# A change to a kernel

A Trainium2 kernel in Tile. Each change is traced through the code before it is run; then its result is given, and at the end why.

## The inputs

From the reference program:

~~~python
D_MODEL = 1024
BATCH = 1
SEQ = 256
DEPTH = 2
HEAD_DIM = 64
D_MIX = D_MODEL
D_FF = 2752
EPS = 1e-6
NEG_INF = -1e30
BLOCK = 128
CONV_CH = D_MODEL // 2
CONV_WIDTH = 31
SWA_Q_HEADS = (D_MIX - CONV_CH) // HEAD_DIM
SWA_KV_HEADS = 2
SWA_GROUP = SWA_Q_HEADS // SWA_KV_HEADS
SWA_WINDOW = 128
EVEN_IN = 2 * CONV_CH + (SWA_Q_HEADS + 2 * SWA_KV_HEADS) * HEAD_DIM
DIL_HEADS = 8
DIL_PAIRS = ((128, 1), (512, 4), (2048, 16))
POOL_CH = D_MIX - DIL_HEADS * HEAD_DIM
POOL_SIZES = (2, 4, 8, 16)
POOL_GROUP = POOL_CH // len(POOL_SIZES)
ODD_IN = 3 * DIL_HEADS * HEAD_DIM + POOL_CH
N_EVEN = (DEPTH + 1) // 2
N_ODD = DEPTH // 2
CTX_LEN = 256
GRID_W = 64
ROPE_THETA = 10000.0
NEG_INF_2 = -1e30
NA_HEADS = 8
NA_WIN_H = 8
NA_WIN_W = 16
DIFF_HEADS = 4
DIFF_QK_DIM = 64
DIFF_V_DIM = 128
DENSE_BLOCK = 128
SWA_Q_HEADS_2 = 16
SWA_KV_HEADS_2 = 4
SWA_BLOCK = 128
PEER_HEADS = 8
PEER_NKEYS = 128
PEER_EXPERTS = PEER_NKEYS * PEER_NKEYS
PEER_QDIM = 256
PEER_TOPK = 16
def setup_inputs(seed=0):
    out = dict(first_inputs(seed))
    for name, value in second_inputs(seed + 1).items():
        if name != "x":
            out[name + "_2"] = value
    return out
def setup_inputs(seed=0):
    import zlib
    import numpy as np
    out = dict(_drawn_inputs(seed))
    spreads = {}
    factors = {'ev_conv_b': 2.997,
     'ev_ln_b': 5.692,
     'ev_q_norm_g': 7.985,
     'ev_k_norm_g': 8.0,
     'ev_sinks': 8.0,
     'od_q_norm_g': 8.0,
     'od_k_norm_g': 8.0,
     'b_mod_2': 3.36,
     'norm1_g_2': 7.694,
     'norm2_g_2': 5.63,
     'na_rpb_2': 8.0,
     'diff_lambda_2': 6.382,
     'diff_subln_g_2': 7.201,
     'swa_sink_2': 8.0}
    for name, (base, spread) in spreads.items():
        noise = np.random.default_rng([zlib.crc32(name.encode()), seed]).standard_normal(out[name].shape)
        drawn = base * np.exp(spread * noise) if base else spread * noise
        out[name] = __import__('jax').numpy.asarray(drawn.astype(out[name].dtype))
    for name, factor in factors.items():
        out[name] = (out[name] * factor).astype(out[name].dtype)
    return out
~~~

## The kernel

This version passes the check below. Parts that the changes do not touch are left out, as marked.

~~~python
import numpy as np
import concourse.bass as bass
import concourse.tile as tile
from concourse import mybir
F = mybir.dt.float32
R = mybir.dt.float32r
I32 = mybir.dt.int32
U32 = mybir.dt.uint32
AF = mybir.ActivationFunctionType
OP = mybir.AluOpType
AX = mybir.AxisListType
PSUM = bass.MemoryType.PSUM
D, S, P, KD = 1024, 256, 128, 8
FF = 2752
FT = (FF + P - 1) // P
EPS = 1e-6
NEG = -1e30
BIG = 3e38
LAM0 = 0.8 - 0.6
NE = 16384
RING0, RING1 = 32, 64
BG = 1000000
ROWS = 2
def _pm(v):
    v = np.asarray(v)
    return np.moveaxis(v.reshape(-1, P), -1, 0)
def _mt(w):
    k, n = w.shape
    return w.reshape(k // P, P, n // P, P).transpose(1, 2, 0, 3).reshape(P, -1)
def _rt(w):
    k, n = w.shape
    return w.reshape(k // P, P, n).transpose(1, 0, 2).reshape(P, -1)
def _pair_cols(w, nh):
    k = w.shape[0]
    return w.reshape(k, 2, nh // 2, 64).transpose(0, 2, 1, 3).reshape(k, nh * 64)
def _gqa_cols(w):
    k = w.shape[0]
    return w.reshape(k, 2, 2, 4, 64).transpose(0, 1, 3, 2, 4).reshape(k, 1024)
VEC = {}
def _vecs(i):
    cols, at = [], 0
    def put(name, a):
        nonlocal at
        a = np.ascontiguousarray(a).reshape(P, -1)
        VEC[name] = (at, a.shape[1])
        at += a.shape[1]
        cols.append(a)
    put("norm_g", _pm(i["norm_g"]))
    put("norm1", _pm(i["norm1_g_2"]))
# ... lines 50 to 62 left out
CON = {}
def _consts():
    cols, at = [], 0
    def put(name, a):
        nonlocal at
        a = np.asarray(a, np.float32).reshape(P, -1)
        CON[name] = (at, a.shape[1])
        at += a.shape[1]
        cols.append(a)
    p = np.arange(P)
    put("ident", np.eye(P))
# ... lines 74 to 92 left out
    put("iota16", np.tile(np.arange(16), (P, 1)))
    put("iota", np.tile(p, (P, 1)))
    return np.concatenate(cols, axis=1)
MSK = ("ev", "odm", "odc", "win")
def _masks():
    d = np.arange(S)[:, None] - np.arange(S)[None, :]
    ev = np.where((d >= 0) & (d < 128), 0.0, NEG)
    c = (((d >= 0) & (d <= 128)) * 1.0 + ((d >= 0) & (d % 4 == 0)) + ((d >= 0) & (d % 16 == 0)))
    odm = np.where(c > 0, 0.0, NEG)
    win = np.where(np.abs(d) <= 128, 0.0, NEG)
    m = np.stack([ev, odm, c, win])
    m = m.reshape(4, 2, P, S).transpose(2, 0, 1, 3).reshape(P, -1)
    cnt = np.stack([1.0 / np.minimum(np.arange(1, S + 1), w) for w in (2, 4, 8, 16)])
    cnt = np.broadcast_to(cnt.reshape(1, -1), (P, 4 * S))
    return np.concatenate([m, cnt], axis=1).astype(np.float32)
def _na_bias(rpb):
    t = np.arange(S)
    r, c = t // 64, t % 64
    cs = np.clip(c - 8, 0, 48)
    dr = r[None, :] - r[:, None] + 7
    dc = c[None, :] - c[:, None] + 15
    ok = (c[None, :] >= cs[:, None]) & (c[None, :] < cs[:, None] + 16)
    b = np.where(ok[None], rpb[:, dr, np.clip(dc, 0, 30)], np.float32(NEG)).astype(rpb.dtype)
    return b.reshape(8, 2, P, S).transpose(2, 0, 1, 3).reshape(P, -1)
def prep(i):
# ... lines 118 to 141 left out
    a["plw"] = i["od_pool_w"][0].transpose(1, 0, 2).reshape(P, -1)
    w = i["w_in_even_2"][0]
    a["e2w"] = np.concatenate([_mt(w[:, :1024]), _rt(w[:, 1024:1536]), _mt(w[:, 1536:2560]), _rt(w[:, 2560:])], axis=1)
    a["e2o"] = _mt(i["w_out_even_2"][0])
    w = i["w_in_odd_2"][0]
    a["o2w"] = np.concatenate([_mt(_gqa_cols(w[:, :1024])), _mt(w[:, 1024:1280]), _rt(w[:, 1280:])], axis=1)
    a["o2o"] = _mt(_gqa_cols(i["w_out_odd_2"][0].T).T)
    a["wmod"] = i["w_mod_2"].reshape(2 * D, 6 * D)
    a["wq"] = np.concatenate([_mt(x) for x in i["peer_wq_2"]])
    k = i["peer_keys_2"]
    a["keys"] = k.reshape(2, 16, P, P).transpose(0, 3, 1, 2).reshape(2 * P, -1)
    a["pu"] = i["peer_u_2"][0]
    a["ut"] = i["peer_u_2"].reshape(2, P, P, KD, P).transpose(0, 4, 2, 3, 1).reshape(2 * P, -1)
    a["pv"] = i["peer_v_2"].reshape(2 * NE, D)
    return {n: np.ascontiguousarray(x) for n, x in a.items()}
class Chain:
    def __init__(self, name, ppool, ps, dma):
        self.name, self.ppool, self.ps, self.dma = name, ppool, ps, dma
        self.cls = {}
    def use(self, pool, **bufs):
        for c, n in bufs.items():
            self.cls[c.strip("_")] = (pool, n)
        return self
class Kern:
    def __init__(self, tc, ap, out, dbg=None):
        self.tc, self.nc, self.ap, self.out, self.dbg = tc, tc.nc, ap, out, dbg or {}
        self.n = 0
    def nm(self, s):
        self.n += 1
        return f"{s}{self.n}"
    def tap(self, name, ap):
        if name in self.dbg:
            self.nc.sync.dma_start(self.dbg[name], ap)
    def const(self, shape, dt=F, name=None):
        return self.cpool.tile(shape, dt, name=name or self.nm("c"))
    def t(self, ch, cls, shape, dt=F):
        n = int(np.prod(shape[1:]))
        lim = {"8": 2048, "4": 1024, "2": 512, "1": 256, "u": 288, "s": 16, "r": 1024, "k": 1024, "x": 1024, "g": 128, "H": 1024, "L": 1024, "a": 256}[cls]
        assert n <= lim, (cls, shape)
        pool, bufs = ch.cls[cls]
        tl = pool.tile([P, lim], dt, name=self.nm(ch.name + cls), tag=ch.name + cls, bufs=bufs)
        v = tl[:, :n]
        if len(shape) == 3:
            v = v.rearrange("p (a b) -> p a b", a=shape[1])
        elif len(shape) == 4:
            v = v.rearrange("p (a b c) -> p a b c", a=shape[1], b=shape[2])
        return v
    def t8(self, ch, dt=F):
        if "8" in ch.cls:
            v = self.t(ch, "8", [P, KD, S], dt)
            return [v[:, k, :] for k in range(KD)]
        v = [self.t(ch, "4", [P, 4, S], dt) for _ in range(2)]
        return [v[k // 4][:, k % 4, :] for k in range(KD)]
    def p(self, ch, n=512):
        tl = ch.ppool.tile([P, 512], F, name=self.nm(ch.name + "p"), tag=ch.name + "p", bufs=ch.ps)
        return tl[:, :n]
    def vec(self, name, i=0, n=1):
        at, _ = VEC[name]
        return self.vt[:, at + i:at + i + n]
    def con(self, name):
        at, n = CON[name]
        return self.ct[:, at:at + n]
    def wt(self, ch, src, rows=P):
        nc = self.nc
        n = src.shape[-1]
        raw = self.t(ch, "r", [P, 1024])
        L = self.t(ch, "L", [P, 1024], R)
        H = self.t(ch, "H", [P, 1024], R)
        f = raw[:rows, :n]
        ch.dma.dma_start(f, src)
        nc.scalar.copy(H[:rows, :n], f)
        nc.vector.tensor_tensor(out=L[:rows, :n], in0=f, in1=H[:rows, :n].bitcast(F), op=OP.subtract)
        return H, L
    def mm3(self, out, w, x, first=True, last=True, skip=False):
        (wh, wl), (xh, xl) = w, x
        mm = self.nc.tensor.matmul
        mm(out, wh, xh, start=first, stop=False, skip_group_check=skip)
        mm(out, wh, xl, start=False, stop=False, skip_group_check=skip)
        mm(out, wl, xh, start=False, stop=last, skip_group_check=skip)
    def split(self, src, H, L, eng=None):
        self.nc.scalar.copy(H, src)
        self.nc.vector.tensor_tensor(out=L, in0=src, in1=H.bitcast(F), op=OP.subtract)
    def mtiles(self, ch, w, ms, x, evac, col0=0, kd=KD):
        xH, xL = x
        ms = list(ms)
        for i in range(0, len(ms), 2):
            grp = ms[i:i + 2]
            ps = self.p(ch)
            for j, m in enumerate(grp):
                c = col0 + m * kd * P
                H, L = self.wt(ch, w[:, c:c + kd * P])
                o = ps[:, j * S:(j + 1) * S]
                for k in range(kd):
                    sl = slice(k * P, (k + 1) * P)
                    self.mm3(o, (H[:, sl], L[:, sl]), (xH[k], xL[k]), k == 0, k == kd - 1)
            for j, m in enumerate(grp):
                evac(m, ps[:, j * S:(j + 1) * S])
    def rtiles(self, ch, w, col0, n, x, evac):
        xH, xL = x
        per = 1024 // n
        pss = [self.p(ch) for _ in range(2)]
        for i in range(KD // per):
            c = col0 + i * 1024
            H, L = self.wt(ch, w[:, c:c + 1024])
            for tt in range(2):
                ts = slice(tt * P, (tt + 1) * P)
                for j in range(per):
                    k = i * per + j
                    sl = slice(j * n, (j + 1) * n)
                    o = pss[tt][:, :n]
                    mm = self.nc.tensor.matmul
                    mm(o, xH[k][:, ts], H[:, sl], start=k == 0, stop=False)
                    mm(o, xL[k][:, ts], H[:, sl], start=False, stop=False)
                    mm(o, xH[k][:, ts], L[:, sl], start=False, stop=k == KD - 1)
        for tt in range(2):
            evac(tt, pss[tt][:, :n])
    def rstd(self, ch, ps, scale):
        nc = self.nc
        n = ps.shape[-1]
        v, r, q = (self.t(ch, "1", [P, n]) for _ in range(3))
        nc.scalar.activation(r, ps, AF.Abs_reciprocal_sqrt, bias=self.eps, scale=scale)
        nc.scalar.activation(v, ps, AF.Identity, bias=self.eps, scale=scale)
        nc.scalar.activation(q, r, AF.Square)
        nc.vector.scalar_tensor_tensor(out=v, in0=v, scalar=-0.5, in1=q, op0=OP.mult, op1=OP.mult)
        nc.vector.scalar_tensor_tensor(out=r, in0=v, scalar=1.5, in1=r, op0=OP.add, op1=OP.mult)
        return r
    def sumsq(self, ch, srcs, w):
        ps = self.p(ch, S)
        for i, s in enumerate(srcs):
            q = self.t(ch, "1", [P, S])
            self.nc.scalar.activation(q, s, AF.Square)
            self.nc.tensor.matmul(ps, w, q, start=i == 0, stop=i == len(srcs) - 1)
        return ps
    def norm(self, ch, x, a, sh=None, keep=False):
        nc = self.nc
        r = self.rstd(ch, self.sumsq(ch, [x[:, k, :] for k in range(KD)], self.con("ones")), 1.0 / D)
        H, L = self.t8(ch, R), self.t8(ch, R)
        h = self.t8(ch) if keep else None
        for k in range(KD):
            t = h[k] if keep else self.t(ch, "1", [P, S])
            nc.vector.scalar_tensor_tensor(out=t, in0=x[:, k, :], scalar=a[:, k:k + 1], in1=r, op0=OP.mult, op1=OP.mult)
            if sh is not None:
                nc.scalar.activation(t, t, AF.Identity, bias=sh[:, k:k + 1])
            self.split(t, H[k], L[k])
        return (H, L, h) if keep else (H, L)
    def axpy(self, x, ps, s):
        self.nc.vector.scalar_tensor_tensor(out=x, in0=ps, scalar=s, in1=x, op0=OP.mult, op1=OP.add)
    def ffn(self, ch, x, fi, a):
# ... lines 290 to 294 left out
        def down(m, rows, gH, gL):
            H, L = self.wt(ch, dn[fi * FF + m * P:fi * FF + m * P + rows, :], rows)
            for j in range(KD):
                o = acc[j // 2][:, (j % 2) * S:(j % 2 + 1) * S]
                sl = slice(j * P, (j + 1) * P)
                self.mm3(o, (H[:rows, sl], L[:rows, sl]), (gH[:rows], gL[:rows]),
                         m == 0 and j % 2 == 0, m == FT - 1 and j % 2 == 1, skip=True)
        for m in range(FT):
            rows = min(P, FF - m * P)
            ps = self.p(ch)
            for g in range(2):
                c = m * 2 * KD * P + g * KD * rows
                H, L = self.wt(ch, gu[fi * P:(fi + 1) * P, c:c + KD * rows])
# ... lines 308 to 321 left out
        for j in range(KD):
            self.axpy(x[:, j, :], acc[j // 2][:, (j % 2) * S:(j % 2 + 1) * S], 0.5)
    def probs(self, ch, q, segs, sink=None, mult=None, causal=False, norm=True):
        nc = self.nc
        ns = len(segs)
        cls = "2" if ns == 1 else "4"
        Pt = self.t(ch, cls, [P, 2, ns * S])
        nm = self.t(ch, "s", [P, 2])
        l = self.t(ch, "s", [P, 4])
        for qt in range(2):
            n = P if causal and qt == 0 else S
            ps = self.p(ch)
            for i, (k, m) in enumerate(segs):
                nc.tensor.matmul(ps[:, i * S:i * S + n], q[:, qt * P:(qt + 1) * P], k[:, :n], start=True, stop=True)
            init = sink if sink is not None else BIG
            b = nm[:, qt:qt + 1]
            sm = {}
            for i, (k, m) in enumerate(segs):
                o = ps[:, i * S:i * S + n]
                if m is None:
                    assert sink is None or i
                    if init is BIG:
                        nc.vector.tensor_reduce(out=b, in_=o, axis=AX.X, op=OP.max, negate=True)
                    else:
                        z = self.t(ch, "s", [P, 1])
                        nc.vector.tensor_reduce(out=z, in_=o, axis=AX.X, op=OP.max, negate=True)
                        nc.vector.tensor_tensor(out=b, in0=z, in1=init, op=OP.min)
                else:
                    sm[i] = self.t(ch, "1", [P, n])
                    nc.vector.tensor_tensor_reduce(out=sm[i], in0=o, in1=m[:, qt, :n], scale=-1.0, scalar=init,
                                                   op0=OP.add, op1=OP.min, accum_out=b)
                init = b
            for i, (k, m) in enumerate(segs):
                o = Pt[:, qt, i * S:i * S + n]
                src, sc = (sm[i], -1.0) if i in sm else (ps[:, i * S:i * S + n], 1.0)
                acc = l[:, 2 * i + qt:2 * i + qt + 1]
                if mult is None:
                    nc.scalar.activation(o, src, AF.Exp, bias=b, scale=sc, accum_out=acc)
                else:
                    nc.scalar.activation(o, src, AF.Exp, bias=b, scale=sc)
                    nc.vector.scalar_tensor_tensor(out=o, in0=o, scalar=1.0, in1=mult[:, qt, :n], op0=OP.mult,
                                                   op1=OP.mult, accum_out=acc)
        lt = l[:, 0:2]
        if ns == 2:
            nc.vector.tensor_tensor(out=lt, in0=lt, in1=l[:, 2:4], op=OP.add)
        if sink is not None:
            e = self.t(ch, "s", [P, 2])
            for qt in range(2):
                nc.scalar.activation(e[:, qt:qt + 1], sink, AF.Exp, bias=nm[:, qt:qt + 1], scale=-1.0)
            nc.vector.tensor_tensor(out=lt, in0=lt, in1=e, op=OP.add)
        r = self.t(ch, "s", [P, 2])
        nc.vector.reciprocal(r, lt)
        if not norm:
            return Pt, r
        for qt in range(2):
            n = P if causal and qt == 0 else ns * S
            nc.vector.tensor_scalar(Pt[:, qt, :n], Pt[:, qt, :n], r[:, qt:qt + 1], None, op0=OP.mult)
        return Pt
    def transP(self, ch, Pt, ns, causal=False):
        nc = self.nc
        out = []
        for i in range(ns):
            ps = self.p(ch)
            sb = self.t(ch, "2", [P, 2, S])
            for st in range(2):
                for qt in range(2):
                    if causal and st == 1 and qt == 0:
                        continue
                    c = i * S + st * P
                    nc.tensor.transpose(ps[:, st * S + qt * P:st * S + (qt + 1) * P], Pt[:, qt, c:c + P], self.con("ident"))
            if causal:
                nc.scalar.copy(sb[:, 0, :], ps[:, :S])
                nc.scalar.copy(sb[:, 1, P:], ps[:, S + P:])
            else:
                nc.scalar.copy(sb.rearrange("p a b -> p (a b)"), ps)
            for st in range(2):
                out.append((sb[:, st, :], 1 if causal and st == 1 else 0))
        return out
    def pv(self, out, pT, vs):
        n = len(pT)
        for i, ((pt, q0), v) in enumerate(zip(pT, vs)):
            self.nc.tensor.matmul(out[:, q0 * P:], v, pt[:, q0 * P:], start=i == 0, stop=i == n - 1)
    def heads(self, ch, specs, oH, oL, tile0):
        for j, pair in enumerate(specs):
            po = self.p(ch, S)
            for s, sp in enumerate(pair):
                Pt = self.probs(ch, sp["q"], sp["segs"], sp.get("sink"), sp.get("mult"), sp.get("causal", False))
                pT = self.transP(ch, Pt, len(sp["segs"]), sp.get("causal", False))
                self.pv(po[s * 64:(s + 1) * 64, :], pT, sp["vs"])
            self.split(po, oH[tile0 + j], oL[tile0 + j])
    def headnorm(self, ch, ps, g, scale=None):
        nc = self.nc
        r = self.rstd(ch, self.sumsq(ch, [ps], self.con("blk")), 1.0 / 64)
        return r
    def bcast_mask(self, ch, i, cls="2"):
        m = self.t(ch, cls, [P, 2, S])
        self.nc.sync.dma_start(m, self.ap["msk"][:, i * 512:(i + 1) * 512].rearrange("p (a b) -> p a b", a=2))
        return m
    def even1(self, ch, x, a):
        nc = self.nc
        W = self.ap["evw"]
        h = self.norm(ch, x, a)
        val, u = {}, {}
        def ev_val(m, ps):
            val[m] = self.t(ch, "1", [P, S])
            nc.scalar.copy(val[m], ps)
        def ev_gate(m, ps):
            g = self.t(ch, "1", [P, S])
            nc.scalar.activation(g, ps, AF.Sigmoid)
            u[m - 4] = self.t(ch, "u", [P, 30 + S])
            nc.gpsimd.memset(u[m - 4][:, :30], 0.0)
            nc.vector.tensor_tensor(out=u[m - 4][:, 30:], in0=val[m - 4], in1=g, op=OP.mult)
        self.mtiles(ch, W, range(0, 4), h, ev_val)
        self.mtiles(ch, W, range(4, 8), h, ev_gate)
        q, kk = {}, {}
        def hn(dst, key, g):
            def f(m, ps):
                r = self.headnorm(ch, ps, g)
                dst[m] = self.t(ch, "1", [P, S])
                nc.vector.scalar_tensor_tensor(out=dst[m], in0=ps, scalar=g, in1=r, op0=OP.mult, op1=OP.mult)
            return f
        gq = self.t(ch, "s", [P, 1])
        nc.vector.tensor_scalar(gq, self.vec("ev_q_norm_g"), 0.125, None, op0=OP.mult)
        self.mtiles(ch, W, [12], h, hn(kk, 0, self.vec("ev_k_norm_g")))
        self.mtiles(ch, W, range(8, 12), h, hn(q, 0, gq))
        v = self.t(ch, "1", [P, 2, P])
        self.rtiles(ch, W, 13 * 1024, P, h, lambda tt, ps: nc.scalar.copy(v[:, tt, :], ps))
        cv = []
        for c in range(4):
            o = self.t(ch, "1", [P, S])
            eng = nc.vector
            w = self.vec("conv_w", c * 31, 31)
            eng.tensor_scalar(o, u[c][:, 0:S], w[:, 0:1], self.vec("conv_b", c), op0=OP.mult, op1=OP.add)
            for j in range(1, 31):
                eng.scalar_tensor_tensor(out=o, in0=u[c][:, j:j + S], scalar=w[:, j:j + 1], in1=o, op0=OP.mult, op1=OP.add)
            cv.append(o)
        oH, oL = self.t8(ch, R), self.t8(ch, R)
        mask = self.bcast_mask(ch, 0)
        specs = []
        for j in range(4):
            pair = []
            for s in range(2):
                hh = j + 4 * s
                b = slice(s * 64, (s + 1) * 64)
                pair.append(dict(q=q[8 + j][b], segs=[(kk[12][b], mask)], vs=[v[:, t, s * 64:(s + 1) * 64] for t in range(2)],
                                 sink=self.nsink[:, hh:hh + 1], causal=True))
            specs.append(pair)
        self.heads(ch, specs, oH, oL, 4)
        ps = self.p(ch, S)
        for c in range(4):
            nc.tensor.matmul(ps, self.con("ones"), cv[c], start=c == 0, stop=c == 3)
        mu = self.t(ch, "1", [P, S])
        nc.scalar.activation(mu, ps, AF.Copy, scale=1.0 / 512)
# ... lines 475 to 477 left out
        for c in range(4):
            nc.vector.tensor_tensor(out=cv[c], in0=cv[c], in1=r, op=OP.mult)
            nc.scalar.activation(cv[c], cv[c], AF.Silu, bias=self.vec("ln_b", c), scale=self.vec("ln_g", c))
            self.split(cv[c], oH[c], oL[c])
        self.mtiles(ch, self.ap["evo"], range(8), (oH, oL), lambda m, ps: self.axpy(x[:, m, :], ps, 1.0))
    def odd1(self, ch, x, a):
        nc = self.nc
        W = self.ap["odw"]
        h = self.norm(ch, x, a)
        q, kk, u = {}, {}, {}
        def hn(dst, g):
            def f(m, ps):
                r = self.headnorm(ch, ps, g)
                dst[m] = self.t(ch, "1", [P, S])
                nc.vector.scalar_tensor_tensor(out=dst[m], in0=ps, scalar=g, in1=r, op0=OP.mult, op1=OP.mult)
            return f
# ... lines 494 to 497 left out
        v = self.t(ch, "4", [P, 2, 512])
        self.rtiles(ch, W, 8192, 512, h, lambda tt, ps: nc.scalar.copy(v[:, tt, :], ps))
        def ev_u(m, ps):
            u[m] = self.t(ch, "1", [P, S])
            nc.scalar.copy(u[m], ps)
        self.mtiles(ch, W, range(4), h, ev_u, col0=12288)
        oH, oL = self.t8(ch, R), self.t8(ch, R)
        mask, mult = self.bcast_mask(ch, 1), self.bcast_mask(ch, 2)
        cnt = self.t(ch, "4", [P, 4, S])
        nc.sync.dma_start(cnt, self.ap["msk"][:, 2048:3072].rearrange("p (a b) -> p a b", a=4))
        specs = []
        for j in range(4):
            pair = []
            for s in range(2):
                b = slice(s * 64, (s + 1) * 64)
                hh = 2 * j + s
                pair.append(dict(q=q[j][b], segs=[(kk[4 + j][b], mask)], mult=mult, causal=True,
                                 vs=[v[:, t, hh * 64:(hh + 1) * 64] for t in range(2)]))
            specs.append(pair)
        self.heads(ch, specs, oH, oL, 0)
        plw = self.wt(ch, self.ap["plw"])
        for g in range(4):
# ... lines 520 to 536 left out
            nc.vector.tensor_scalar(t, ps, self.vec("pool_scale", g), None, op0=OP.mult)
            self.split(t, oH[4 + g], oL[4 + g])
        self.mtiles(ch, self.ap["odo"], range(8), (oH, oL), lambda m, ps: self.axpy(x[:, m, :], ps, 1.0))
    def modsetup(self):
        self.sc = self.const([P, KD, 2])
        self.nc.scalar.activation(self.sc.rearrange("p a b -> p (a b)"), self.vec("c", 0, 16), AF.Silu)
        self.mod = [(self.const([P, 2, 6, KD]), self.const([P, 2, 2, KD])) for _ in range(2)]
    def modulation(self, ch, l):
        nc = self.nc
        mod, ga = self.mod[l]
        for r in range(3):
            ps = self.p(ch)
            for k in range(KD):
                for h in range(2):
# ... lines 551 to 553 left out
                    for j in range(2):
                        q = (2 * h + j) * 32
                        nc.tensor.matmul(ps[q:q + 2, :], self.sc[:, k, :], raw[:, j * 512:(j + 1) * 512], start=k == 0,
                                         stop=k == KD - 1, skip_group_check=True)
            sb = self.t(ch, "2", [P, 512])
            nc.gpsimd.memset(sb, 0.0)
            for j in range(4):
                nc.scalar.copy(sb[32 * j:32 * j + 2, :], ps[32 * j:32 * j + 2, :])
            pt = self.p(ch)
            for i in range(4):
                nc.tensor.transpose(pt[:, i * P:(i + 1) * P], sb[:, i * P:(i + 1) * P], self.con("ident"))
            for t in range(2):
                m = slice(r * 16, (r + 1) * 16)
                nc.vector.tensor_tensor(out=mod[:, t].rearrange("p a b -> p (a b)")[:, m].rearrange("p (j i) -> p j i", j=4),
                                        in0=pt.rearrange("p (i j q) -> p q j i", i=4, j=4)[:, t],
                                        in1=self.vec("b_mod", l * 48 + r * 16, 16).rearrange("p (j i) -> p j i", j=4), op=OP.add)
        for t in range(2):
            for i, (nm, c) in enumerate((("norm1", 1), ("norm2", 4))):
                nc.vector.scalar_tensor_tensor(out=ga[:, t, i], in0=mod[:, t, c], scalar=1.0,
                                               in1=self.vec(nm, l * KD, KD), op0=OP.add, op1=OP.mult)
    def rope(self, ch, ps, cos, sin):
        nc = self.nc
        t0 = self.t(ch, "1", [P, S])
        nc.scalar.copy(t0, ps)
        p2 = self.p(ch, S)
        nc.tensor.matmul(p2, self.con("perm"), t0, start=True, stop=True)
        b = self.t(ch, "1", [P, S])
        nc.vector.tensor_tensor(out=b, in0=p2, in1=self.con(sin), op=OP.mult)
        nc.vector.tensor_tensor(out=t0, in0=t0, in1=self.con(cos), op=OP.mult)
        o = self.t(ch, "1", [P, S])
        nc.vector.tensor_tensor(out=o, in0=t0, in1=b, op=OP.add)
        return o
    def e2_proj(self, ch, h, rope):
        nc = self.nc
        W = self.ap["e2w"]
        d = {}
        kv = None if rope else [self.t(ch, "k", [P, 4, S]) for _ in range(2)]
        def cp(key, scale, dst=None):
            def f(m, ps):
                o = self.t(ch, "1", [P, S]) if dst is None else dst[:, m % 4, :]
                nc.scalar.activation(o, ps, AF.Copy, scale=scale)
                d[key, m % 4] = o
            return f
        def rp(key, c, s):
            def f(m, ps):
                d[key, m % 4] = self.rope(ch, ps, c, s)
            return f
        va, vb = (self.t(ch, "4" if rope else "k", [P, 2, 512]) for _ in range(2))
        self.mtiles(ch, W, range(0, 4), h, cp("qa", 0.125))
        self.mtiles(ch, W, range(4, 8), h, cp("ka", 1.0, kv and kv[0]))
        self.rtiles(ch, W, 8192, 512, h, lambda tt, ps: nc.scalar.copy(va[:, tt, :], ps))
        self.mtiles(ch, W, range(0, 4), h, rp("qb", "cos8", "sin8") if rope else cp("qb", 0.125), col0=12288)
        self.mtiles(ch, W, range(4, 8), h, rp("kb", "cos", "sin") if rope else cp("kb", 1.0, kv[1]),
                    col0=12288)
        self.rtiles(ch, W, 20480, 512, h, lambda tt, ps: nc.scalar.copy(vb[:, tt, :], ps))
        d["va"], d["vb"] = va, vb
        return d
    def e2_attn(self, ch, d, c, x, gate):
        nc = self.nc
        oH, oL = self.t8(ch, R), self.t8(ch, R)
        specs = []
        for j in range(4):
            pair = []
            if c:
                nb = self.t(ch, "4", [P, 2, 2, S])
                nc.sync.dma_start(nb, self.ap["nab"][:, j * 1024:(j + 1) * 1024].rearrange("p (h a b) -> p h a b", h=2, a=2))
            for s in range(2):
                b = slice(s * 64, (s + 1) * 64)
                hh = 2 * j + s
                hs = slice(hh * 64, (hh + 1) * 64)
                segs = [(c["ka", j][b], None)] if c else []
                segs.append((d["ka", j][b], nb[:, s] if c else None))
                vs = ([c["va"][:, t, hs] for t in range(2)] if c else []) + [d["va"][:, t, hs] for t in range(2)]
                pair.append(dict(q=d["qa", j][b], segs=segs, vs=vs))
            self.heads(ch, [pair], oH, oL, j)
        for j in range(4):
            E, r = [], []
            for s in range(2):
                b = slice(s * 64, (s + 1) * 64)
                segs = ([(c["kb", j][b], None)] if c else []) + [(d["kb", j][b], None)]
                e, rr = self.probs2(ch, d["qb", j][b], segs)
                E.append(e)
                r.append(rr)
            ns = len(segs)
            r1 = self.t(ch, "s", [P, 2])
            nc.vector.tensor_scalar(r1, r[1], self.lam, None, op0=OP.mult)
            for qt in range(2):
                nc.vector.tensor_scalar(E[1][:, qt], E[1][:, qt], r1[:, qt:qt + 1], None, op0=OP.mult)
                nc.vector.scalar_tensor_tensor(out=E[0][:, qt], in0=E[0][:, qt], scalar=r[0][:, qt:qt + 1], in1=E[1][:, qt],
                                               op0=OP.mult, op1=OP.subtract)
            pT = self.transP(ch, E[0], ns)
            vsl = slice(j * P, (j + 1) * P)
            vs = ([c["vb"][:, t, vsl] for t in range(2)] if c else []) + [d["vb"][:, t, vsl] for t in range(2)]
            po = self.p(ch, S)
            self.pv(po, pT, vs)
            rr = self.rstd(ch, self.sumsq(ch, [po], self.con("ones")), 1.0 / P)
            t = self.t(ch, "1", [P, S])
            nc.vector.scalar_tensor_tensor(out=t, in0=po, scalar=self.subg, in1=rr, op0=OP.mult, op1=OP.mult)
            self.split(t, oH[4 + j], oL[4 + j])
        self.mtiles(ch, self.ap["e2o"], range(8), (oH, oL), lambda m, ps: self.axpy(x[:, m, :], ps, gate[:, m:m + 1]))
    def probs2(self, ch, q, segs):
        nc = self.nc
        ns = len(segs)
        E = self.t(ch, "2" if ns == 1 else "4", [P, 2, ns * S])
        nm = self.t(ch, "s", [P, 2])
        l = self.t(ch, "s", [P, 2])
        for qt in range(2):
            ps = self.p(ch, ns * S)
            for i, (k, _) in enumerate(segs):
                nc.tensor.matmul(ps[:, i * S:(i + 1) * S], q[:, qt * P:(qt + 1) * P], k, start=True, stop=True)
            b = nm[:, qt:qt + 1]
            nc.vector.tensor_reduce(out=b, in_=ps, axis=AX.X, op=OP.max, negate=True)
            nc.scalar.activation(E[:, qt], ps, AF.Exp, bias=b, accum_out=l[:, qt:qt + 1])
        r = self.t(ch, "s", [P, 2])
        nc.vector.reciprocal(r, l)
        return E, r
    def o2(self, ch, x, hx, hc, gate):
        nc = self.nc
        W = self.ap["o2w"]
        q, kx, kc = {}, {}, {}
        self.mtiles(ch, W, range(8, 10), hc, lambda m, ps: (kc.__setitem__(m - 8, self.t(ch, "1", [P, S])),
                                                          nc.scalar.copy(kc[m - 8], ps)))
        vx = self.t(ch, "2", [P, 2, S])
        vc = self.t(ch, "2", [P, 2, S])
        self.rtiles(ch, W, 10240, S, hc, lambda tt, ps: nc.scalar.copy(vc[:, tt, :], ps))
        self.mtiles(ch, W, range(8, 10), hx, lambda m, ps: kx.__setitem__(m - 8, self.rope(ch, ps, "cos", "sin")))
        self.rtiles(ch, W, 10240, S, hx, lambda tt, ps: nc.scalar.copy(vx[:, tt, :], ps))
        self.mtiles(ch, W, range(0, 8), hx, lambda m, ps: q.__setitem__(m, self.rope(ch, ps, "cos8", "sin8")))
        oH, oL = self.t8(ch, R), self.t8(ch, R)
        mask = self.bcast_mask(ch, 3)
        for j in range(8):
            a = j // 4
            pair = []
            for s in range(2):
                kv = 2 * a + s
                hh = kv * 4 + j % 4
                b = slice(s * 64, (s + 1) * 64)
                ks = slice(kv * 64, (kv + 1) * 64)
                pair.append(dict(q=q[j][b], segs=[(kx[a][b], mask), (kc[a][b], None)], sink=self.nsink[:, 8 + hh:9 + hh],
                                 vs=[vx[:, t, ks] for t in range(2)] + [vc[:, t, ks] for t in range(2)]))
            self.heads(ch, [pair], oH, oL, j)
        self.mtiles(ch, self.ap["o2o"], range(8), (oH, oL), lambda m, ps: self.axpy(x[:, m, :], ps, gate[:, m:m + 1]))
    def route(self, ch, h, layer):
        nc = self.nc
        keys = self.ap["keys"][layer * P:(layer + 1) * P, :]
        W = self.ap["wq"][layer * P:(layer + 1) * P, :]
        sv = [self.t(ch, "1", [P, 16, 16]) for _ in range(2)]
        si = [self.t(ch, "1", [P, 16, 16], U32) for _ in range(2)]
        def top(vals, m8, i8, n=P):
            nc.vector.max(out=m8[:, 0:8], in_=vals)
            nc.vector.max_index(out=i8[:, 0:8], in_max=m8[:, 0:8], in_values=vals)
            nc.vector.match_replace(out=vals, in_to_replace=m8[:, 0:8], in_values=vals, imm_value=-BIG)
            nc.vector.max(out=m8[:, 8:16], in_=vals)
            nc.vector.max_index(out=i8[:, 8:16], in_max=m8[:, 8:16], in_values=vals)
        def ev(m, ps):
            qT = self.t(ch, "1", [P, S])
            nc.scalar.copy(qT, ps)
            ky = self.t(ch, "1", [P, P])
            ch.dma.dma_start(ky, keys[:, m * P:(m + 1) * P])
            pp = self.p(ch, S)
            for tt in range(2):
                nc.tensor.matmul(pp[:, tt * P:(tt + 1) * P], qT[:, tt * P:(tt + 1) * P], ky, start=True, stop=True)
            sc = self.t(ch, "1", [P, 2, P])
            nc.scalar.copy(sc.rearrange("p a b -> p (a b)"), pp)
            for tt in range(2):
                top(sc[:, tt], sv[tt][:, m], si[tt][:, m])
        self.mtiles(ch, W, range(16), h, ev)
        res = []
        io = self.con("iota16")[:, None, :].to_broadcast([P, 16, 16])
        for tt in range(2):
            sif = self.t(ch, "1", [P, 16, 16])
            nc.vector.tensor_copy(sif, si[tt])
            fv = self.t(ch, "1", [P, 8, 16])
            fi = self.t(ch, "1", [P, 8, 16], U32)
            for h2 in range(8):
                cand = self.t(ch, "1", [P, 16, 16])
                nc.vector.tensor_tensor(out=cand, in0=sv[tt][:, 2 * h2, :, None].to_broadcast([P, 16, 16]),
                                        in1=sv[tt][:, 2 * h2 + 1, None, :].to_broadcast([P, 16, 16]), op=OP.add)
                top(cand.rearrange("p a b -> p (a b)"), fv[:, h2], fi[:, h2])
            idx = []
            for side in range(2):
                part = self.t(ch, "1", [P, 8, 16], U32)
                if side == 0:
                    nc.vector.tensor_scalar(part, fi, 4, None, op0=OP.logical_shift_right)
                else:
                    nc.vector.tensor_scalar(part, fi, 15, None, op0=OP.bitwise_and)
                pf = self.t(ch, "1", [P, 8, 16])
                nc.vector.tensor_copy(pf, part)
                out = self.t(ch, "1", [P, 8, 16])
                for h2 in range(8):
                    oh = self.t(ch, "1", [P, 16, 16])
                    nc.vector.tensor_tensor(out=oh, in0=pf[:, h2, :, None].to_broadcast([P, 16, 16]), in1=io, op=OP.is_equal)
                    nc.vector.tensor_tensor(out=oh, in0=oh, in1=sif[:, 2 * h2 + side, None, :].to_broadcast([P, 16, 16]),
                                            op=OP.mult)
                    nc.vector.tensor_reduce(out=out[:, h2], in_=oh, axis=AX.X, op=OP.add)
                idx.append(out)
            g = self.t(ch, "1", [P, 8, 16])
            nc.vector.tensor_tensor(out=g, in0=fv, in1=fv[:, :, 0:1].to_broadcast([P, 8, 16]), op=OP.subtract)
# ... lines 752 to 755 left out
            nc.vector.tensor_tensor(out=g, in0=g, in1=z[:, :, None].to_broadcast([P, 8, 16]), op=OP.mult)
            res.append((idx[0], idx[1], g))
        return res
    def peer_dense(self, ch, x, layer, a, sh, gate, ring):
# ... lines 760 to 764 left out
        for tt in range(2):
            pt = self.p(ch, 3 * P)
            for j in range(3):
                nc.tensor.transpose(pt[:, j * P:(j + 1) * P], res[tt][j].rearrange("p a b -> p (a b)"), self.con("ident"))
            tr = self.t(ch, "2", [P, 3, P])
            nc.scalar.copy(tr.rearrange("p a b -> p (a b)"), pt)
            for c in range(8):
                st = self.t(ch, "8", [P, P, 16])
                for q in range(4):
                    t0 = c * 16 + q * 4
                    A = self.t(ch, "2", [P, 4, P])
                    nc.vector.tensor_tensor(out=A, in0=tr[:, 0, t0:t0 + 4, None].to_broadcast([P, 4, P]),
                                            in1=iota[:, None, :].to_broadcast([P, 4, P]), op=OP.is_equal)
                    B = self.t(ch, "2", [P, 4, P])
                    ps = self.p(ch)
                    for t in range(4):
                        nc.vector.tensor_scalar(B[:, t, :], iota, tr[:, 1, t0 + t:t0 + t + 1], tr[:, 2, t0 + t:t0 + t + 1],
                                                op0=OP.is_equal, op1=OP.mult)
                        nc.tensor.matmul(ps[:, t * P:(t + 1) * P], A[:, t, :], B[:, t, :], start=True, stop=True)
                    nc.scalar.copy(st[:, :, q * 4:(q + 1) * 4].rearrange("p e t -> p t e"),
                                   ps.rearrange("p (t e) -> p t e", t=4))
                k = tt * 8 + c
                nc.scalar.dma_start(gd[:, k, :], st.rearrange("p e t -> p (e t)"))
        ut = self.ap["ut"][layer * P:(layer + 1) * P, :]
        pv = self.ap["pv"][layer * NE:(layer + 1) * NE, :].rearrange("(a b) d -> a b d", b=P)
        acts = {}
        G = None
        acc = None
        for e in range(P + ring):
            if e < P:
                H, L = self.wt(ch, ut[:, e * 1024:(e + 1) * 1024])
# ... lines 796 to 806 left out
            if v % 8 == 0:
                G = self.t(ch, "8", [P, 16, 8, 16])
# ... lines 809 to 816 left out
            H, L = self.wt(ch, pv[:, v, :])
            for j in range(KD):
                sl = slice(j * P, (j + 1) * P)
                self.mm3(acc[j // 2][:, (j % 2) * S:(j % 2 + 1) * S], (H[:, sl], L[:, sl]), (wH, wL),
                         v == 0 and j % 2 == 0, v == P - 1 and j % 2 == 1, skip=True)
        for j in range(KD):
            self.axpy(x[:, j, :], acc[j // 2][:, (j % 2) * S:(j % 2 + 1) * S], gate[:, j:j + 1])
    def gather_route(self, ch, x, layer, a, sh):
        nc = self.nc
        H, L, h32 = self.norm(ch, x, a, sh, keep=True)
        res = self.route(ch, (H, L), layer)
        out = []
        for tt in range(2):
            hr = self.t(ch, "4", [P, 1024])
            for half in range(2):
                ps = self.p(ch)
                for k in range(4):
                    nc.tensor.transpose(ps[:, k * P:(k + 1) * P], h32[half * 4 + k][:, tt * P:(tt + 1) * P], self.con("ident"))
                nc.scalar.copy(hr[:, half * 512:(half + 1) * 512], ps)
            i1, i2, g = res[tt]
# ... lines 837 to 842 left out
            nc.vector.tensor_copy(gg, g.rearrange("p a b -> p (a b)"))
            out.append((hr, idx, gg))
        return out
    def gather(self, ch, x, routes, gate):
        nc = self.nc
        pu, pv = self.ap["pu"], self.ap["pv"]
        for tt, (hr, idx, g) in enumerate(routes):
            act = self.t(ch, "g", [P, P])
            for k in range(P):
# ... lines 852 to 860 left out
            for k in range(P):
                r = self.t(ch, "x", [P, 1024])
                nc.gpsimd.indirect_dma_start(out=r, out_offset=None, in_=pv,
                                             in_offset=bass.IndirectOffsetOnAxis(ap=idx[:, k:k + 1], axis=0))
                if k == 0:
# ... lines 866 to 868 left out
            for half in range(2):
                ps = self.p(ch)
                for k in range(4):
                    kk = half * 4 + k
                    nc.tensor.transpose(ps[:, k * P:(k + 1) * P], acc[:, kk * P:(kk + 1) * P], self.con("ident"))
                for k in range(4):
                    kk = half * 4 + k
                    self.axpy(x[:, kk, tt * P:(tt + 1) * P], ps[:, k * P:(k + 1) * P], gate[:, kk:kk + 1])
    def build(self):
# ... lines 878 to 881 left out
        def late(off):
            p0 = tc.cur_priority
            tc.cur_priority = p0 + off
            yield
            tc.cur_priority = p0
        with ExitStack() as es:
            ec = es.enter_context
            sb = lambda n, e=ec: e(tc.tile_pool(name=n, bufs=1))
            self.cpool = sb("const")
            pp = ec(tc.tile_pool(name="ps", bufs=1, space=PSUM))
            dr = ec(tc.tile_pool(name="dram", bufs=1, space=bass.MemoryType.DRAM))
            self.gd = dr.tile([P, 16, 2048], F, name="gd")
            M = Chain("m", pp, 6, nc.sync).use(sb("w"), r=3, H=2, L=2)
            B = Chain("b", pp, 2, nc.gpsimd)
# ... lines 896 to 906 left out
            row = self.const([P, 280], name="row")
            nc.scalar.dma_start(row, bass.AP(tensor=ap["row"].tensor, offset=ap["row"].offset, ap=[[0, P], [1, 280]]))
            self.nsink = self.const([P, 24], name="nsink")
            nc.vector.tensor_scalar(self.nsink, row[:, :24], -1.0, None, op0=OP.mult)
# ... lines 911 to 921 left out
            self.modsetup()
            ng = lambda l, i: self.vec("norm_g", (l * 3 + i) * KD, KD)
            md = lambda l, t, c: self.mod[l][0][:, t, c]
            ga = lambda l, t, i: self.mod[l][1][:, t, i]
            gat = ExitStack()
            B.use(sb("gat", gat.enter_context), _4=6, x=ROWS, g=6, s=12)
            bkv = ExitStack()
            B.use(sb("bkv", bkv.enter_context), k=4)
            with ExitStack() as ph:
# ... lines 931 to 933 left out
                with late(0):
# ... lines 935 to 937 left out
                    if "ctx0" in st:
                        hc = self.norm(B, cx, ga(0, 1, 0), md(0, 1, 0))
                        dc = self.e2_proj(B, hc, False)
                        self.e2_attn(B, dc, None, cx, md(0, 1, 2))
                        self.tap("c_attn", cx)
# ... lines 943 to 964 left out
            with ExitStack() as ph:
                M.use(sb("mA2", ph.enter_context), _8=3, _4=6, _2=6, _1=30, s=12)
                if "x0" in st:
                    hx = self.norm(M, x, ga(0, 0, 0), md(0, 0, 0))
                    dx = self.e2_proj(M, hx, True)
                    self.e2_attn(M, dx, dc, x, md(0, 0, 2))
                    self.tap("x_attn0", x)
# ... lines 972 to 996 left out
ALL = ("ffn0", "even1", "ffn1", "odd1", "ffn3", "mod", "ctx0", "x0", "ctx0p", "x0p", "x1", "x1p")
def kernel(**inputs):
    import concourse.bacc as _bacc
    from concourse.bass_utils import run_bass_kernel_spmd as _run
    arrays = prep(inputs)
    nc = _bacc.Bacc("TRN2", target_bir_lowering=False, num_devices=1)
    ap = {n: nc.dram_tensor("in_" + n, a.shape, mybir.dt.from_np(a.dtype), kind="ExternalInput").ap() for n, a in arrays.items()}
    out = nc.dram_tensor("out", (P, KD * S), F, kind="ExternalOutput").ap()
    with tile.TileContext(nc) as tc:
        k = Kern(tc, ap, out)
        k.stages = ALL
# ... lines 1008 to 1012 left out
~~~

## The check

Each version is built for the chip and then run in the instruction-level simulator with its race detector on. The run must end, and the outputs must be finite and agree with the reference within bounds. A version can fail by a data race, a semaphore race, a deadlock, NaN or inf, wrong values, a read of memory that it has not written, or a refusal by the build. The simulator fills memory that was never written with NaN and refuses most reads of bytes that still belong to an earlier tile. Tile gives a tile its slot at its first write; tiles of one tag take their slots in the order in which the code first writes them, while other ready work may be reordered; a deadlock over slots is found when the kernel is built.

## Change 1, to the kernel above

~~~diff
--- before.py
+++ after.py
@@ -193,7 +193,7 @@
         v = [self.t(ch, "4", [P, 4, S], dt) for _ in range(2)]
         return [v[k // 4][:, k % 4, :] for k in range(KD)]
     def p(self, ch, n=512):
-        tl = ch.ppool.tile([P, 512], F, name=self.nm(ch.name + "p"), tag=ch.name + "p", bufs=ch.ps)
+        tl = ch.ppool.tile([P, 512], F, name=self.nm(ch.name + "p"), tag="p", bufs=8)
         return tl[:, :n]
     def vec(self, name, i=0, n=1):
         at, _ = VEC[name]
@@ -402,12 +402,22 @@
         for i, ((pt, q0), v) in enumerate(zip(pT, vs)):
             self.nc.tensor.matmul(out[:, q0 * P:], v, pt[:, q0 * P:], start=i == 0, stop=i == n - 1)
     def heads(self, ch, specs, oH, oL, tile0):
+        def soft(j):
+            return [self.probs(ch, sp["q"], sp["segs"], sp.get("sink"), sp.get("mult"), sp.get("causal", False))
+                    for sp in specs[j]]
+        nxt = soft(0)
         for j, pair in enumerate(specs):
+            Ps = nxt
+            if j + 1 < len(specs):
+                nxt = soft(j + 1)
             po = self.p(ch, S)
-            for s, sp in enumerate(pair):
-                Pt = self.probs(ch, sp["q"], sp["segs"], sp.get("sink"), sp.get("mult"), sp.get("causal", False))
-                pT = self.transP(ch, Pt, len(sp["segs"]), sp.get("causal", False))
-                self.pv(po[s * 64:(s + 1) * 64, :], pT, sp["vs"])
+            pTs = [self.transP(ch, Pt, len(sp["segs"]), sp.get("causal", False)) for Pt, sp in zip(Ps, pair)]
+            n = len(pTs[0])
+            for i in range(n):
+                for s, sp in enumerate(pair):
+                    pt, q0 = pTs[s][i]
+                    self.nc.tensor.matmul(po[s * 64:(s + 1) * 64, q0 * P:], sp["vs"][i], pt[:, q0 * P:], start=i == 0,
+                                          stop=i == n - 1, skip_group_check=True)
             self.split(po, oH[tile0 + j], oL[tile0 + j])
     def headnorm(self, ch, ps, g, scale=None):
         nc = self.nc
@@ -612,6 +622,7 @@
         nc = self.nc
         oH, oL = self.t8(ch, R), self.t8(ch, R)
         specs = []
+        specs = []
         for j in range(4):
             pair = []
             if c:
@@ -625,7 +636,8 @@
                 segs.append((d["ka", j][b], nb[:, s] if c else None))
                 vs = ([c["va"][:, t, hs] for t in range(2)] if c else []) + [d["va"][:, t, hs] for t in range(2)]
                 pair.append(dict(q=d["qa", j][b], segs=segs, vs=vs))
-            self.heads(ch, [pair], oH, oL, j)
+            specs.append(pair)
+        self.heads(ch, specs, oH, oL, 0)
         for j in range(4):
             E, r = [], []
             for s in range(2):
@@ -681,6 +693,7 @@
         self.mtiles(ch, W, range(0, 8), hx, lambda m, ps: q.__setitem__(m, self.rope(ch, ps, "cos8", "sin8")))
         oH, oL = self.t8(ch, R), self.t8(ch, R)
         mask = self.bcast_mask(ch, 3)
+        specs = []
         for j in range(8):
             a = j // 4
             pair = []
@@ -691,7 +704,8 @@
                 ks = slice(kv * 64, (kv + 1) * 64)
                 pair.append(dict(q=q[j][b], segs=[(kx[a][b], mask), (kc[a][b], None)], sink=self.nsink[:, 8 + hh:9 + hh],
                                  vs=[vx[:, t, ks] for t in range(2)] + [vc[:, t, ks] for t in range(2)]))
-            self.heads(ch, [pair], oH, oL, j)
+            specs.append(pair)
+        self.heads(ch, specs, oH, oL, 0)
         self.mtiles(ch, self.ap["o2o"], range(8), (oH, oL), lambda m, ps: self.axpy(x[:, m, :], ps, gate[:, m:m + 1]))
     def route(self, ch, h, layer):
         nc = self.nc
~~~

### Trace

**Step 1. Hunks, in order.**
- `p()`: the PSUM tag changes from `ch.name + "p"` with `bufs=ch.ps` (6 for `M`, 2 for `B`) to one tag `"p"` with `bufs=8`, in the one pool `pp`.
- `heads`: `soft(j)` computes both `probs` of a pair; pair j+1 is computed before the transposes and PV of pair j. The PV matmuls of the two halves of `po` alternate, with `skip_group_check=True`.
- `e2_attn`: a second `specs = []`; all four pairs are collected, then one `heads(ch, specs, oH, oL, 0)`. Tiles touched: `nb` of class `"4"`, and `Pt`.
- `o2`: eight pairs collected, then one `heads` call. Classes `"4"`, `"2"`, `"1"`, `"s"`.

**Step 2. PSUM size.** Each tile is `[P, 512]` fp32, 2048 bytes, one bank. Eight are 16 KiB per partition, which the Trainium skill's PSUM page gives as the whole memory. Before, 6 + 2 was also eight. Space closes.

**Step 3. Can the shared tag itself run out?** The largest printed long holding is the accumulators: `ffn` and `peer_dense` index `acc[j // 2]` for j up to 7, so four banks. That leaves four for the `ps` of the gate matmuls and for the other chain. The tag makes one chain's first writes follow the other's in code order, which costs overlap, but along code order the four remaining banks are enough for the printed code: `rtiles` takes two, `probs` takes one per `qt`. The allocations in the left-out parts of `ffn` and `peer_dense` are unseen. Nothing printed makes this tag alone stop.

**Step 4. The alternating PV matmuls.** Do the two halves of `po` clear each other's bits? For s = 0 the output is `po[0:64]`, quadrants 0 and 1; for s = 1 it is `po[64:128]`, quadrants 2 and 3. The order is i=0 s=0 (start), i=0 s=1 (start), i=1 s=0, i=1 s=1. The PSUM page states that `first_mm` clears bits over the bank times the quadrants written, and that groups in different quadrants of one bank are independent. So the start at s = 1 leaves the bits of s = 0. In the causal case `q0 = 1` for i = 1, so columns 128 to 255 accumulate on bits set by i = 0, which wrote all 256. The contraction is 128 rows in each, so no separate row tiles arise. Numbers close.

**Step 5. `tile0 + j`.** In `e2_attn` the old call passed one pair and `j`; the new passes 0 with j = 0..3, giving `oH[0..3]`. In `o2`, `oH[0..7]`. The same tiles. `nb[:, s]` is bound to each j's tile object when its dict is made, so no late binding occurs. The doubled `specs = []` is harmless.

**Step 6. Slots of class `"4"` in `x0`.** The phase line is `M.use(sb("mA2", ph.enter_context), _8=3, _4=6, _2=6, _1=30, s=12)`: six slots under tag `m4`. `e2_proj(M, hx, True)` has `rope` true, so `va, vb = (self.t(ch, "4" if rope else "k", ...))` takes two. Both stay live: `va` is read by PV inside `heads`, `vb` in the second loop. `t8` uses class `"8"` here, so it takes none of these.

In `e2_attn`, `c` is `dc`, so each j runs `nb = self.t(ch, "4", [P, 2, 2, S])` and its DMA. These four DMAs now all stand in the code before `heads`. The first writes under `m4` are therefore va, vb, nb0, nb1, nb2, nb3: six of six. The seventh is `Pt` of pair 0, s = 0, because `segs` has two entries and `cls = "2" if ns == 1 else "4"`. In the old order `nb` of j was followed at once by its pair's work, with room for `Pt`.

**Step 7. Can a slot be freed before that `Pt` is written?** The candidates are the readers of the six:
- va: last read by PV of pair 3. vb: read later still.
- nb1, nb2, nb3: last read in `probs` of pairs 1, 2, 3.
- nb0: read by `nc.vector.tensor_tensor_reduce(out=sm[i], in0=o, in1=m[:, qt, :n], ...)` at s = 0 and s = 1, for both `qt`.

The reduces write `sm` in class `"1"` and `b` in `nm`, not `Pt`. So the question is whether the four reads of nb0 can run ahead while the Exp into `Pt` waits. Other ready work may be reordered, so this depends on their own tiles.

**Step 8. The tiles those reads need.** For s = 0: `nm00` is first written by `tensor_reduce(out=b, ...)` for the segment with `m is None`. Both `qt` reads can run: two banks, two `sm` tiles. Class `"1"` holds qa, ka, qb, kb, 16 of 30, so `sm` has room.

For s = 1: `b` is a column of `nm01`, from tag `ms`. The order under `ms` in code is `nm00` (reduce), `l00`, `r00`, then `nm01`. `l00` is first written by `nc.scalar.activation(o, src, AF.Exp, bias=b, scale=sc, accum_out=acc)`, whose `o` is `Pt[:, qt, ...]`. `r00` is first written by `nc.vector.reciprocal(r, lt)`, which reads `l00`. Tiles of one tag are first written in code order, so `nm01` cannot be written until that Exp has run. Twelve `s` slots do not help; the order binds, not the count.

**Step 9. The cycle.** The Exp of pair 0, s = 0 needs a slot of `m4` for `Pt`. The only slot that could come free first is nb0's, which needs the s = 1 reads. Those reads follow the write of `nm01`, which follows `l00` and `r00`, which follow the Exp. The other five slots come free only after `probs` of later pairs or PV, whose `nm` tiles stand still later in the same order. No semaphore or bank choice breaks this. The build's slot assignment finds no ready instruction to advance it.

**Step 10. Remaining places.** In `ctx0`, `c` is None, so no `nb` exists and `Pt` is class `"2"`; code order there holds four `Pt` and then up to two transposed tiles. The `"2"` count of chain `B` in that phase is left out, as are the pools for `even1`, `odd1` and `o2`. Whether these also fall short is not settled by printed lines, and such a shortage would be of the same kind.

**Step 11. Forecast.** The PSUM tag, the alternating accumulation and the indices close. The certain fault is in `x0`: va, vb and four `nb` tiles fill `_4=6`, and the first `Pt` waits on nb0, whose second reader waits behind that same `Pt` through tag `ms`. It holds for every schedule, and it should be met when the kernel is built, before any value is computed: a deadlock over slots.

Verdict before the run: it deadlocks (chance of passing: 4 in 100).

### Result

The version deadlocked.

~~~text
DeadlockException: Deadlock detected!
Tile mH3314_18799 (needed by I-18801, InstTensorCopy from kernel.py::212) is waiting for a slot of tag 'mH' of pool 'w' (bufs=2); all of that tag's slots are held by mH3307_18736, mH3310_18766.
Tile m43108_18101 (needed by I-18110, InstActivation from kernel.py::359) is waiting for a slot of tag 'm4' of pool 'mA2' (bufs=6); all of that tag's slots are held by m42976_17361, m42977_17362, m43104_18093, m43105_18095, m43106_18097, m43107_18099.
Tile mr3322_18890 (needed by I-18893, InstDMACopy from kernel.py::211) is waiting for a slot of tag 'mr' of pool 'w' (bufs=3); all of that tag's slots are held by mr3312_18797, mr3315_18827, mr3319_18860.
If the tiles on a line above must be live at the same time, raise bufs= for their tag or give some of them another tag.
  line 1019, in kernel: with tile.TileContext(nc) as tc:
~~~

## Trying a fix

Steps 6 to 9 found it: tag m4 of mA2, bufs=6, is held by m42976, m42977 (va, vb) and m43104 to m43107 (the nb tiles); m43108, the first Pt, waits. A repair must keep the biases outside tag m4; class "8" has room.

~~~diff
--- before.py
+++ after.py
@@ -626,7 +626,7 @@
         for j in range(4):
             pair = []
-            if c:
-                nb = self.t(ch, "4", [P, 2, 2, S])
-                nc.sync.dma_start(nb, self.ap["nab"][:, j * 1024:(j + 1) * 1024].rearrange("p (h a b) -> p h a b", h=2, a=2))
+            if c and j % 2 == 0:
+                nb = self.t(ch, "8", [P, 4, 2, S])
+                nc.sync.dma_start(nb, self.ap["nab"][:, j * 1024:(j + 2) * 1024].rearrange("p (h a b) -> p h a b", h=4, a=2))
             for s in range(2):
                 b = slice(s * 64, (s + 1) * 64)
@@ -634,5 +634,5 @@
                 hs = slice(hh * 64, (hh + 1) * 64)
                 segs = [(c["ka", j][b], None)] if c else []
-                segs.append((d["ka", j][b], nb[:, s] if c else None))
+                segs.append((d["ka", j][b], nb[:, 2 * (j % 2) + s] if c else None))
                 vs = ([c["va"][:, t, hs] for t in range(2)] if c else []) + [d["va"][:, t, hs] for t in range(2)]
                 pair.append(dict(q=d["qa", j][b], segs=segs, vs=vs))
~~~

Tag m4 then holds va, vb and four Pt: six of six. Under m8, with three slots, two bias tiles and oH fit once the projections release H and L; oL takes the first bias tile's slot after soft(1), which precedes the first split in code. No pool grows. The risk is o2, whose left-out counts must hold four Pt and four transposed tiles per pair, or free them by reordering. Chance of passing: 77 in 100.

The patched version passed the check.

The run confirms that the build assigns every slot and the simulation agrees with the reference; the patched version was not run on a chip. The patch cures the fault for the check and keeps the collected pairs. It gives up early loading of the biases of pairs 2 and 3 only, since the second bias tile waits for `H` or `L`, and one slot now serves two pairs. The try's word "must" is too strong: the message also offers raising `bufs` for the tag, which would leave the biases in `m4`, though the printed lines do not show whether the memory has room for more slots. The slot counts in `o2` stay unseen, though its eight-pair list passed.

## Why change 1 failed

The rule that decides is the one stated with the check: tiles of one tag are first written in code order, so a tile whose last reader waits behind the blocked write, directly or through the order of another tag, keeps its slot. Before the change, `self.heads(ch, [pair], oH, oL, j)` right after each `nb` protected these lines: the readers of one `nb` came in the code before the next `nb`.

On a chip. The build stops while the instructions are being ordered, so no program exists and nothing reaches a chip.

The trace in hindsight. Steps 6 to 9 decided it, and they hold. Step 3's doubt about left-out accumulator lines, and step 10's about the other phases, rested on unseen lines. The patched version keeps the shared `tag="p"` and the eight-pair list in `o2`, and it passed, so neither stops the build there.

To carry over. When a loop that allocates a tile and uses it at once becomes a loop that builds a list first, count that tag's slots in first-write order, long-lived tiles included. Then check whether every holder's last reader waits behind the tile that needs the slot, directly or through the order of another tag; one holder that can be released first lets that tile be written.
